# A change to a kernel

A Trainium2 kernel in Tile. Each change is traced through the code before it is run; then its result is given, and at the end why.

## The inputs

From the reference program:

~~~python
D_MODEL = 1024
BATCH = 1
SEQ = 2048
DEPTH = 1
HEAD_DIM = 64
SWA_Q_HEADS = 8
SWA_KV_HEADS = 2
SWA_GROUP = SWA_Q_HEADS // SWA_KV_HEADS
SWA_WINDOW = 128
SB_HEADS = 8
BLOCK = 128
N_EXPERTS = 32
N_GROUPS = 8
EXPERTS_PER_GROUP = N_EXPERTS // N_GROUPS
TOP_K = 2
D_EXPERT = 512
MOE_BLOCK = 128
LN_EPS = 1e-5
DEEPNORM_ALPHA = (2 * DEPTH) ** 0.25
DEEPNORM_BETA = (8 * DEPTH) ** -0.25
PROJ_SIZES = (SWA_Q_HEADS * HEAD_DIM, SWA_KV_HEADS * HEAD_DIM, SWA_KV_HEADS * HEAD_DIM,
              SB_HEADS * HEAD_DIM, SB_HEADS * HEAD_DIM, SB_HEADS * HEAD_DIM,
              D_MODEL, D_MODEL)
VALUE_SLOTS = (2, 5)
kernel_name = "hybrid_swa_stickbreak_groupmoe_deepnorm"
_drawn_inputs = setup_inputs
def setup_inputs(seed: int = 0) -> dict:
    key = jax.random.key(seed)
    ks = jax.random.split(key, 16)
    n_in = sum(PROJ_SIZES)
    col_scale = jnp.concatenate([
        jnp.full((n,), DEEPNORM_BETA if i in VALUE_SLOTS else 1.0, jnp.float32)
        for i, n in enumerate(PROJ_SIZES)])
    d_a = SWA_Q_HEADS * HEAD_DIM
    d_b = SB_HEADS * HEAD_DIM
    nrm = lambda k, shape: jax.random.normal(k, shape, jnp.float32)
    return {
        "x": nrm(ks[0], (BATCH, SEQ, D_MODEL)),
        "w_in": nrm(ks[1], (DEPTH, D_MODEL, n_in)) * (D_MODEL ** -0.5) * col_scale,
        "b_in": 0.02 * nrm(ks[2], (DEPTH, n_in)),
        "attn_sinks": nrm(ks[3], (DEPTH, SWA_Q_HEADS)),
        "w_branch_a": nrm(ks[4], (DEPTH, d_a, D_MODEL)) * (d_a ** -0.5) * DEEPNORM_BETA,
        "w_branch_b": nrm(ks[5], (DEPTH, d_b, D_MODEL)) * (d_b ** -0.5) * DEEPNORM_BETA,
        "w_out": nrm(ks[6], (DEPTH, D_MODEL, D_MODEL)) * (D_MODEL ** -0.5) * DEEPNORM_BETA,
        "ln1_g": 1.0 + 0.02 * nrm(ks[7], (DEPTH, D_MODEL)),
        "ln1_b": 0.02 * nrm(ks[8], (DEPTH, D_MODEL)),
        "w_router": nrm(ks[9], (D_MODEL, N_EXPERTS)) * (D_MODEL ** -0.5),
        "router_bias": 0.01 * nrm(ks[10], (N_EXPERTS,)),
        "w_gate": nrm(ks[11], (DEPTH, N_EXPERTS, D_MODEL, D_EXPERT)) * (D_MODEL ** -0.5),
        "w_up": nrm(ks[12], (DEPTH, N_EXPERTS, D_MODEL, D_EXPERT)) * (D_MODEL ** -0.5) * DEEPNORM_BETA,
        "w_down": nrm(ks[13], (DEPTH, N_EXPERTS, D_EXPERT, D_MODEL)) * (D_EXPERT ** -0.5) * DEEPNORM_BETA,
        "ln2_g": 1.0 + 0.02 * nrm(ks[14], (DEPTH, D_MODEL)),
        "ln2_b": 0.02 * nrm(ks[15], (DEPTH, D_MODEL)),
    }
def setup_inputs(seed=0):
    import zlib
    import numpy as np
    out = dict(_drawn_inputs(seed))
    spreads = {}
    factors = {'b_in': 4.62, 'attn_sinks': 5.38, 'ln2_g': 2.873, 'ln2_b': 2.865}
    for name, (base, spread) in spreads.items():
        noise = np.random.default_rng([zlib.crc32(name.encode()), seed]).standard_normal(out[name].shape)
        drawn = base * np.exp(spread * noise) if base else spread * noise
        out[name] = __import__('jax').numpy.asarray(drawn.astype(out[name].dtype))
    for name, factor in factors.items():
        out[name] = (out[name] * factor).astype(out[name].dtype)
    return out
~~~

## The kernel

This version passes the check below. Parts that the changes do not touch are left out, as marked.

~~~python
import bisect
from contextlib import ExitStack
import numpy as np
import concourse.bass as bass
from concourse.bass import ds
import concourse.tile as tile
from concourse import mybir
from concourse._compat import with_exitstack
F32 = mybir.dt.float32
F32R = mybir.dt.float32r
BF16 = mybir.dt.bfloat16
I32 = mybir.dt.int32
AF = mybir.ActivationFunctionType
OP = mybir.AluOpType
AX = mybir.AxisListType
PSUM = bass.MemoryType.PSUM
T = 2048
D = 1024
KD = 8
HD = 64
HALF = 1024
BLK = 128
NEG = -1.0e30
ROWS = T + 128
CAPB = 192
GRP = (0, 6, 1, 5, 2, 3, 4, 7)
WIDE = (4, 3, 2, 2, 2, 1, 0, 0)
MIX = {4: (0, 1, 2, 3), 3: (0, 3, 1, 2), 2: (0, 2, 1, 3), 1: (1, 0, 2, 3), 0: (0, 1, 2, 3)}
SLOT = [4 * p + r for p in GRP for r in MIX[WIDE[p]]]
BIG = [r < WIDE[p] for p in GRP for r in MIX[WIDE[p]]]
DONE = (1, 3, 5, 7, 9, 11, 14, 16)
NOV = 32
TROW = 33 * ROWS // 128
SYNC = mybir.DependencyInfo(mybir.DependencyClass.Sync, mybir.DependencyReason.DATA)
NOSYNC = mybir.DependencyInfo(mybir.DependencyClass.NoSync, mybir.DependencyReason.DATA)
NPACE = 32 * 48
LEAD = 12.5
LEAD_END = -4.0
ALPHA = 2.0 ** 0.25
EPS = 1e-5
class Layer:
    def __init__(self, ctx, tc, io, scr):
        self.ctx, self.tc, self.nc = ctx, tc, tc.nc
        self.io, self.scr = io, scr
        self.sb = ctx.enter_context(tc.tile_pool(name="sb", bufs=1))
        self.ps = ctx.enter_context(tc.tile_pool(name="ps", bufs=1, space=PSUM))
        self.n = 0
        self.work, self.mark_w, self.mark_i = 0.0, [], []
    BUFS = {"X": 8, "V": 5, "A": 2, "R": 2, "F": 5, "G": 4, "H": 6, "Y": 2, "C": 2, "Z": 3, "B": 4}
    WORDS = {"X": 2048, "V": 2048, "A": 2048, "R": 2056, "F": 1024, "G": 512, "H": 512, "Y": 1024, "C": 256,
             "Z": 1024, "B": 128}
    def t(self, tag, shape, dt=F32, name=None):
        self.n += 1
        w = int(np.prod(shape[1:]))
        assert w <= self.WORDS[tag], (tag, shape)
        return self.sb.tile(shape, dt, name=f"{name or tag}_{self.n}", tag=tag, bufs=self.BUFS[tag])
    def p(self, tag, shape, dt=F32):
        self.n += 1
        return self.ps.tile(shape, dt, name=f"p{tag}_{self.n}", tag=tag, bufs=2)
    def c(self, name, shape, dt=F32, tag=None):
        return self.sb.tile(shape, dt, name=name, tag=tag or name, bufs=1)
    def split(self, src, hi, lo, lo_eng=None):
        nc = self.nc
        nc.scalar.activation(hi, src, AF.Copy)
        (lo_eng or nc.vector).tensor_tensor(lo, src, hi, op=OP.subtract)
    def consts(self):
        nc, io = self.nc, self.io
        ji = self.ji = self.c("ji", [128, 128], I32)
        nc.gpsimd.iota(ji, pattern=[[1, 128]], base=0, channel_multiplier=-1)
        self.ident = self.c("ident", [128, 128])
        nc.vector.tensor_scalar(self.ident, ji, 0.0, None, op0=OP.is_equal)
# ... lines 72 to 74 left out
        nc.vector.tensor_scalar(self.negmask, ji, 0.0, NEG, op0=OP.is_ge, op1=OP.mult)
        self.binT = self.c("binT", [128, 29])
        nc.sync.dma_start(self.binT, io["binT"])
        self.sinks = self.c("sinks", [128, 8])
    def late_consts(self):
        nc, io = self.nc, self.io
        self.bv = self.t("R", [128, 640], F32, "bv")
        nc.sync.dma_start(self.bv, io["bv"].to_broadcast([128, 640]))
        nc.sync.dma_start(self.sinks, io["sinks"].to_broadcast([128, 8]))
        self.ab = self.t("R", [128, 8, 256], F32, "ab")
        nc.sync.dma_start(self.ab, io["alibi"])
    def first_loads(self, j):
        nc = self.nc
        src = self.io["xT"].rearrange("(k p) t -> p k t", p=128)
        wh = self.t("F", [128, KD, 128], F32R, "wh")
        wl = self.t("F", [128, KD, 128], F32R, "wl")
        hi = [self.t("X", [128, 4, 512], F32R, "xh") for _ in range(2)]
        lo = [self.t("X", [128, 4, 512], F32R, "xl") for _ in range(2)]
        for k in range(KD):
            if k % 4 == 0:
                st = self.t("Z", [128, 4, 128], F32, "ws")
                nc.sync.dma_start(st, self.io["w_in"][j][:, k:k + 4])
                self.split(st, wh[:, k:k + 4], wl[:, k:k + 4])
            st = self.t("H", [128, 512], F32, "xs")
# ... lines 99 to 102 left out
    def load_x(self, c):
        nc = self.nc
        hi, lo = [], []
        for q in range(2):
            hi.append(self.t("X", [128, 4, 512], F32R, "xh"))
            lo.append(self.t("X", [128, 4, 512], F32R, "xl"))
        src = self.io["xT"].rearrange("(k p) t -> p k t", p=128)
        for k in range(0, KD, 2):
            st = self.t("Z", [128, 2, 512], F32, "xs")
# ... lines 112 to 115 left out
    def load_w(self, j, tag="F"):
        nc = self.nc
        st = self.t("Z", [128, KD, 128], F32, "ws")
        nc.sync.dma_start(st, self.io["w_in"][j])
        if tag == "F":
            wh = self.t("F", [128, KD, 128], F32R, "wh")
            wl = self.t("F", [128, KD, 128], F32R, "wl")
        else:
            w = self.t(tag, [128, 2, KD, 128], F32R, "w")
            wh, wl = w[:, 0], w[:, 1]
        self.split(st, wh, wl)
        return wh, wl
    def proj(self, ps, w, x, pace=None):
        nc = self.nc
        ins = []
        (wh, wl), (xh, xl) = w, x
        for k in range(KD):
            h, l = xh[k // 4][:, k % 4, :], xl[k // 4][:, k % 4, :]
            ins.append(nc.tensor.matmul(ps, wh[:, k, :], h, start=k == 0, stop=False))
            ins.append(nc.tensor.matmul(ps, wh[:, k, :], l, start=False, stop=False))
            ins.append(nc.tensor.matmul(ps, wl[:, k, :], h, start=False, stop=k == KD - 1))
        if pace is not None:
            for i, q in enumerate(ins):
                f = (pace + i) / NPACE
                at = f * self.work - LEAD + (LEAD - LEAD_END) * f ** 20
                j = bisect.bisect_right(self.mark_w, at) - 1
                if j >= 0:
                    self.tc.add_manual_dep(q.ins, self.mark_i[j].ins.name, NOSYNC, reason="order")
    def qk_tile(self, j, c, x, w):
        nc = self.nc
        ps = self.p("mm", [128, 512])
        self.proj(ps, w, x)
        hi = self.t("G", [128, 512], F32R, "qkh")
        lo = self.t("G", [128, 512], F32R, "qkl")
        b = self.binT[:, j:j + 1]
        nc.scalar.activation(hi, ps, AF.Identity, bias=b)
        nc.vector.scalar_tensor_tensor(lo, ps, b, hi, op0=OP.add, op1=OP.subtract)
        cs = slice(c * 512, (c + 1) * 512)
        nc.sync.dma_start(self.scr["qkh"][j * 128:(j + 1) * 128, cs], hi.bitcast(F32))
        nc.sync.dma_start(self.scr["qkl"][j * 128:(j + 1) * 128, cs], lo.bitcast(F32))
    def v_weights(self, g):
        nc = self.nc
        wv = self.io["w_v"]
        his, los = [], []
        for k0 in (0, 4):
# ... lines 161 to 189 left out
    def load_k(self, row, k0, k1):
        nc = self.nc
        kt = self.t("V", [128, k1 - k0], F32R, "kt")
        nc.sync.dma_start(kt[0:64, :].bitcast(F32), self.scr["qkh"][row:row + 64, k0:k1])
        nc.sync.dma_start(kt[64:128, :].bitcast(F32), self.scr["qkl"][row:row + 64, k0:k1])
        return kt
    def load_v(self, hd, b0, b1):
        vt = self.t("V", [128, b1 - b0, 128], F32R, "vt")
        self.nc.sync.dma_start(vt.bitcast(F32), self.scr["v"][hd, :, b0:b1, :])
        return vt
    def load_q(self, row, q0, q1):
        nc = self.nc
        qt = self.t("V", [128, 2, q1 - q0], F32R, "qt")
        for s, nm in ((0, "qkh"), (1, "qkl")):
            for r in range(2):
                nc.sync.dma_start(qt[r * 64:(r + 1) * 64, s, :].bitcast(F32), self.scr[nm][row:row + 64, q0:q1])
        return qt
    def score(self, z, qt, q0, kt, k0, n, last=True):
        nc = self.nc
        nc.tensor.matmul(z, qt[:, 0, q0:q0 + 128], kt[:, k0:k0 + n], start=True, stop=False)
        return nc.tensor.matmul(z, qt[:, 1, q0:q0 + 128], kt[:, k0:k0 + n], start=False, stop=last)
    def swa(self, half, g, pr):
        nc = self.nc
        b0 = half * 8
# ... lines 214 to 219 left out
        for i in range(8):
# ... lines 221 to 230 left out
            st = self.sb.tile([128, 6, 2], F32, name=f"st{self.n}", tag="st", bufs=4)
# ... lines 232 to 262 left out
    def combine(self, y, o):
        nc = self.nc
        t = self.t("C", [64, 2, 128], F32, "oc")
        nc.scalar.activation(t, o[64:128], AF.Copy)
        return nc.vector.tensor_tensor(y, o[0:64], t, op=OP.add)
    def sb_head(self, half, h):
        nc = self.nc
        b0 = half * 8
# ... lines 271 to 275 left out
        for pj in range(4):
# ... lines 277 to 282 left out
            for c in range(top, -1, -1):
                at = self.t("A", [128, 2, 4, 2, 128], F32R, "at")
                nbs = [min(4, nk - 4 * c) for nk in nks]
                for a in range(2):
# ... lines 287 to 290 left out
                    k0 = c * 512
                    wz = max(w, 256)
                    diag = c == top
                    z = self.p("z", [128, wz])
                    i = self.score(z, qt, (2 * pj + a) * 128, kt, k0, wz, last=not diag)
                    self.work += 2 * max(wz, 256) / 512 * 0.216 + nb * (0.107 + 0.109)
                    self.mark_w.append(self.work)
                    self.mark_i.append(i)
                    if diag:
                        nc.tensor.matmul(z[:, w - 128:w], self.identb, self.negmask, start=False, stop=True)
# ... lines 301 to 304 left out
                    if diag:
                        nc.gpsimd.memset(kp[:, k0 + w:k0 + w + 1], 1.0)
                    init = 1.0 if diag else kp[:, k0 + w:k0 + w + 1]
                    nc.vector.tensor_tensor_scan(kp[:, k0:k0 + w][:, ::-1], z[:, :w][:, ::-1], s[:, :w], init,
                                                 op0=OP.mult, op1=OP.bypass)
                    nc.gpsimd.tensor_tensor(s[:, :w], s[:, :w], kp[:, k0 + 1:k0 + w + 1], op=OP.mult)
                    aT = self.p("aT", [128, nb, 128])
                    for i in range(nb):
                        nc.tensor.transpose(aT[:, i, :], s[:, i * 128:(i + 1) * 128], self.ident)
                    self.split(aT, at[:, 0, :nb, a, :], at[:, 1, :nb, a, :])
                if nbs[0] < nbs[1]:
                    for r in range(2):
                        nc.gpsimd.memset(at[:, r, nbs[1] - 1, 0, :].bitcast(F32), 0.0)
                for i in range(nbs[1] - 1, -1, -1):
                    for r in range(2):
                        nc.tensor.matmul(o, vt[:, 4 * c + i, :], at[:, r, i], start=(c == top and i == nbs[1] - 1 and r == 0),
                                         stop=(c == 0 and i == 0 and r == 1))
            self.combine(ys[:, 2 * (pj % 2):2 * (pj % 2) + 2, :], o)
            if pj % 2 == 1:
                c = half * 2 + pj // 2
                nc.sync.dma_start(self.scr["yT"][512 + h * 64:512 + (h + 1) * 64, c * 512:(c + 1) * 512],
                                  ys.rearrange("p b q -> p (b q)"))
    def gate_tile(self, j, c, x, pace, w):
        nc = self.nc
        ps = self.p("mm", [128, 512])
        self.proj(ps, w, x, pace)
        sg = self.t("G", [128, 512], F32, "sg")
        nc.scalar.activation(sg, ps, AF.Sigmoid, bias=self.binT[:, 13 + j:14 + j])
        nc.sync.dma_start(self.scr["gate"][j * 128:(j + 1) * 128, c * 512:(c + 1) * 512], sg)
    def gates(self, xs, w):
        ws = {(0, 0): w}
        seq = []
        for h in range(2):
            for j in range(0, 16, 2):
                a, b = [(h, j, 0), (h, j, 1)], [(h, j + 1, 0), (h, j + 1, 1)]
                seq += [a[0], b[0], a[1], b[1]] if (h, j) in ((0, 14), (1, 0)) else a + b
        for i, (h, j, ci) in enumerate(seq):
            if (h, j) not in ws:
                ws[h, j] = self.load_w(13 + j)
            self.gate_tile(j, 2 - 2 * h + ci, xs[ci], i * 24, ws[h, j])
            if h == 0 and not any(q[0] == 0 and q[2] == ci for q in seq[i + 1:]):
                xs[ci] = self.load_x(ci)
    def small(self, shape, dt=F32):
        self.n += 1
        return self.sb.tile(shape, dt, name=f"sm_{self.n}", tag="sm" + str(int(np.prod(shape[1:]))),
                            bufs=4 if np.prod(shape[1:]) < 16 else 2 if np.prod(shape[1:]) < 64 else 1)
    def b(self, shape, dt=F32):
        return self.t("B", shape, dt)
    def norm_consts(self, i):
        nc = self.nc
        gb = self.t("V" if i == 1 else "R", [128, 2, D], F32, "gb")
        nc.sync.dma_start(gb[:, 0, :], self.io[f"ln{i}_g"].to_broadcast([128, D]))
        nc.sync.dma_start(gb[:, 1, :], self.io[f"ln{i}_b"].to_broadcast([128, D]))
        return gb
    def rstd(self, var, n=1):
        v = self.nc.vector
        q = (self.small if n < 3 else self.b)([128, 5, n])
        x, hx, w, y = (q[:, i] for i in range(4))
        v.tensor_scalar(x, var, EPS, None, op0=OP.add)
        v.tensor_scalar(y.bitcast(I32), x.bitcast(I32), 1, None, op0=OP.logical_shift_right)
        v.tensor_scalar(hx, var, EPS, 0.5, op0=OP.add, op1=OP.mult)
        v.tensor_scalar(y.bitcast(I32), y.bitcast(I32), -1.0, float(0x5f3759df), op0=OP.mult, op1=OP.add)
        for i in range(3):
            if n == 1:
                v.scalar_tensor_tensor(w, y, hx, y, op0=OP.mult, op1=OP.mult)
            else:
                v.tensor_tensor(w, y, y, op=OP.mult)
                v.tensor_tensor(w, w, hx, op=OP.mult)
            v.scalar_tensor_tensor(y, w, 1.5, y, op0=OP.subtract, op1=OP.mult, reverse0=True)
        return y
    def moments(self, st):
        mv = self.small([128, 2])
        self.nc.vector.bn_aggr(mv, st)
        return mv[:, 0:1], mv[:, 1:2]
    def tail_setup(self):
        nc = self.nc
        io = self.io
# ... lines 382 to 393 left out
        self.rb = self.c("rb", [128, 32])
        nc.sync.dma_start(self.rb, io["rbias"].to_broadcast([128, 32]))
        self.io8 = self.c("io8", [128, 8])
        nc.gpsimd.iota(self.io8, pattern=[[1, 8]], base=-8, channel_multiplier=0, allow_small_or_imprecise_dtypes=True)
        self.tri = self.c("tri", [128, 128], BF16, "negmask")
        nc.vector.tensor_scalar(self.tri, self.ji, 0.0, None, op0=OP.is_gt)
        self.ones = self.c("ones", [128, 128], BF16, "identb")
        nc.vector.memset(self.ones, 1.0)
        self.run = self.c("run", [128, 32], BF16)
        nc.vector.memset(self.run, 0.0)
        self.tok = self.c("tok", [128, 16, 2], I32)
        nc.gpsimd.memset(self.tok, 0)
        nc.gpsimd.iota(self.tok[:, :, 0], pattern=[[128, 16]], base=0, channel_multiplier=1)
        self.irow = self.c("irow", [128, 32])
        nc.gpsimd.iota(self.irow, pattern=[[1, 32]], base=1, channel_multiplier=0, allow_small_or_imprecise_dtypes=True)
        self.icol = self.c("icol", [32, 1])
        nc.gpsimd.iota(self.icol, pattern=[[0, 1]], base=0, channel_multiplier=1, allow_small_or_imprecise_dtypes=True)
        self.lt = self.c("lt", [32, 32])
        nc.vector.tensor_scalar(self.lt, self.ji[0:32, 0:32], 0.0, None, op0=OP.is_lt)
        self.gc = self.c("gc", [128, 96])
        nc.sync.dma_start(self.gc, io["groups"].to_broadcast([128, 96]))
        self.ogs = self.c("ogs", [128, 16, 8], BF16)
        self.grk = self.c("grk", [128, 16], F32, "sinks")
        self.scats = []
        pi = self.t("H", [128, 256], I32, "padi")
        nc.gpsimd.iota(pi, pattern=[[1, 256]], base=0, channel_multiplier=TROW)
        nc.vector.tensor_scalar(pi, pi, 127, None, op0=OP.bitwise_and)
        pad = self.t("H", [128, 256, 2], I32, "pad")
        nc.vector.memset(pad, 0)
        nc.vector.tensor_scalar(pad[:, :, 0], pi, float(T), None, op0=OP.add)
        tv = self.scr["tab"].rearrange("(p r) v -> p r v", r=TROW)
        for i in range(0, TROW, 256):
            n = min(256, TROW - i)
            nc.sync.dma_start(tv[:, i:i + n, :], pad[:, :n, :])
        zz = self.t("Z", [128, D], F32, "zero")
        nc.vector.memset(zz, 0.0)
        nc.sync.dma_start(self.scr["x1"][T:T + 128], zz)
        nc.sync.dma_start(self.scr["y"][T:T + 128], zz)
    def out_weights(self):
        nc = self.nc
        self.woh, self.wol = [], []
        src = self.io["w_out"].rearrange("(k p) n -> p k n", p=128)
        for k0 in range(0, KD, 2):
            wh = self.t("X", [128, 2, D], F32R, "woh")
            wl = self.t("X", [128, 2, D], F32R, "wol")
            for k in range(2):
                st = self.t("Z", [128, D], F32, "wos")
                nc.sync.dma_start(st, src[:, k0 + k, :])
                self.split(st, wh[:, k, :], wl[:, k, :])
            self.woh.append(wh)
            self.wol.append(wl)
    def tail_chunk(self, c):
        nc = self.nc
        cs = slice(c * 512, (c + 1) * 512)
        yh, yl = [], []
        for q in range(2):
            hi = self.t("V", [128, 4, 512], F32R, "yh")
            lo = self.t("V", [128, 4, 512], F32R, "yl")
            m = 1 if c else 2
            for k in range(0, 4, m):
                st = self.t("H" if m == 1 else "Z", [128, m, 512], F32, "yst")
                r = (q * 4 + k) * 128
                nc.sync.dma_start(st, self.scr["yT"][r:r + m * 128, cs].rearrange("(k p) t -> p k t", p=128))
                self.split(st, hi[:, k:k + m, :], lo[:, k:k + m, :])
            yh.append(hi)
            yl.append(lo)
        if c == 0:
            self.out_weights()
        mh = [self.t("A", [128, 4, 512], F32R, "mh") for _ in range(2)]
        ml = [self.t("R", [128, 4, 512], F32R, "ml") for _ in range(2)]
        for n in range(8):
# ... lines 465 to 470 left out
            for q in range(2):
# ... lines 472 to 477 left out
                r = (q * 8 + n) * 128
                nc.sync.dma_start(g, self.scr["gate"][r:r + 128, cs])
                nc.vector.tensor_tensor(g, ps, g, op=OP.mult)
                ms.append(g)
            nc.gpsimd.tensor_tensor(ms[0], ms[0], ms[1], op=OP.add)
            self.split(ms[0], mh[n // 4][:, n % 4, :], ml[n // 4][:, n % 4, :])
        def rows(g0, g1):
            aff = self.t("C", [128, g1 - g0, 32])
            for tb in range(g0, g1):
                self.tail_rows(c, tb, mh, ml, aff[:, tb - g0, :])
            return g0, g1, aff
        def route(g0, g1, aff):
            nc.scalar.activation(aff, aff, AF.Sigmoid)
            self.route(c * 4 + g0, g1 - g0, aff, c == 3 and g1 == 4)
        if c < 3:
            route(*rows(0, 4))
        else:
            for g in ((0, 1), (1, 3), (3, 4)):
                route(*rows(*g))
    def tail_rows(self, c, tb, mh, ml, aff):
        nc = self.nc
        rows = slice(c * 512 + tb * 128, c * 512 + (tb + 1) * 128)
        z = self.t("Z", [128, D], F32, "z")
        nc.sync.dma_start(z, self.io["x"][rows])
        st = self.small([128, 2, 6])
        ts = slice(tb * 128, (tb + 1) * 128)
# ... lines 504 to 515 left out
        for nh in range(2):
            ns = slice(nh * 512, (nh + 1) * 512)
            nc.vector.scalar_tensor_tensor(z[:, ns], z[:, ns], mean, self.gb[:, 0, ns], op0=OP.subtract, op1=OP.mult)
        lg = self.logits(z, "mm" if c == 3 else "o")
        r = self.rstd(var)
        for h, q in ((0, self.bwr), (32, aff)):
            nc.vector.scalar_tensor_tensor(aff, lg[:, h:h + 32], r, q, op0=OP.mult, op1=OP.add)
        if c == 3:
            nc.scalar.activation(z, z, AF.Copy, scale=r)
            nc.gpsimd.tensor_tensor(z, z, self.gb[:, 1], op=OP.add)
        else:
            for nh in range(2):
                ns = slice(nh * 512, (nh + 1) * 512)
                nc.vector.scalar_tensor_tensor(z[:, ns], z[:, ns], r, self.gb[:, 1, ns], op0=OP.mult, op1=OP.add)
        nc.sync.dma_start(self.scr["x1"][rows], z)
        nc.scalar.activation(z, z, AF.Copy, scale=ALPHA)
        nc.sync.dma_start(self.scr["y"][rows], z)
    def logits(self, z, tag):
        nc = self.nc
# ... lines 535 to 548 left out
        return lg
    def route(self, b0, n, aff, last):
        nc = self.nc
        v = nc.vector
# ... lines 553 to 556 left out
        cmp = self.t("H", [128, m, 4, 4], F32, "cmp")
        nc.gpsimd.memset(cmp.rearrange("p m i j -> p m (i j)")[:, :, ::5], 0.0)
        for i in range(4):
            if i:
# ... lines 561 to 565 left out
        v.tensor_reduce(cnt, cmp, axis=AX.X, op=OP.add)
# ... lines 567 to 593 left out
        v.tensor_reduce(sm, ex, axis=AX.X, op=OP.add)
# ... lines 595 to 605 left out
        v.scalar_tensor_tensor(dst, i2, float(ROWS), r2, op0=OP.mult, op1=OP.add)
# ... lines 607 to 668 left out
        inc, exc, base = (k[:, 2].rearrange("p (i g) -> p i g", g=8)[:, i] for i in range(3))
# ... lines 670 to 677 left out
        v.tensor_reduce(rank, m, axis=AX.X, op=OP.add)
        v.tensor_tensor(o, self.gc[:, 72:80, None].to_broadcast(sh), rank[:, None, :].to_broadcast(sh), op=OP.is_equal)
        v.tensor_tensor(m, o, tok[:, None, :].to_broadcast(sh), op=OP.mult)
        v.tensor_reduce(cnt, m, axis=AX.X, op=OP.add)
# ... lines 682 to 706 left out
    def overflow_list(self):
        nc = self.nc
        v = nc.vector
        w = self.b([32, 3, 32])
        n, inc, exc = (w[:, i] for i in range(3))
        x = self.b([32, 4, 32])
        a, m, b, junk = (x[:, i] for i in range(4))
        ni = self.t("C", [32, 32], I32)
        cap = self.gc[0:32, 32:64]
        v.tensor_tensor(a, self.srt[:, 1], cap, op=OP.subtract)
        v.tensor_scalar(a, a, 0.0, 127.0, op0=OP.max, op1=OP.add)
        v.tensor_copy(ni, a)
        v.tensor_scalar(ni, ni, 7, None, op0=OP.logical_shift_right)
        v.tensor_copy(n, ni)
        v.tensor_tensor_scan(inc, n, n, 0.0, op0=OP.add, op1=OP.bypass)
        v.tensor_tensor(exc, inc, n, op=OP.subtract)
        self.ovn = self.c("ovn", [1, 2], I32)
        v.tensor_copy(self.ovn[:, 0:1], inc[0:1, 31:32])
        v.tensor_tensor(self.late[:, 1:2], self.late[:, 0:1], inc[0:1, 31:32], op=OP.add)
        v.tensor_scalar(self.ovn[:, 1:2], self.late[:, 1:2], 1.0, 16.0, op0=OP.min, op1=OP.mult)
        v.tensor_scalar(m, exc, self.icol, None, op0=OP.is_le)
        v.scalar_tensor_tensor(m, inc, self.icol, m, op0=OP.is_gt, op1=OP.mult)
        v.scalar_tensor_tensor(b, exc, -128.0, cap, op0=OP.mult, op1=OP.add)
        r = self.small([32, 6])
        v.scalar_tensor_tensor(junk, m, 1.0, self.srt[:, 0], op0=OP.mult, op1=OP.mult, accum_out=r[:, 0:1])
        v.scalar_tensor_tensor(junk, m, 1.0, b, op0=OP.mult, op1=OP.mult, accum_out=r[:, 1:2])
        v.scalar_tensor_tensor(r[:, 2:3], self.icol, 128.0, r[:, 1:2], op0=OP.mult, op1=OP.add)
        v.tensor_scalar(r[:, 3:4], r[:, 0:1], 1.0, float(ROWS), op0=OP.add, op1=OP.mult)
        v.tensor_tensor(r[:, 4:5], r[:, 2:3], r[:, 3:4], op=OP.add)
        v.tensor_scalar(r[:, 5:6], r[:, 4:5], float(33 * ROWS - 128), None, op0=OP.min)
        po = self.p("o", [1, 2, 32])
        nc.tensor.matmul(po[:, 0], r[:, 0:1], self.ident[0:32, 0:32], start=True, stop=True)
        nc.tensor.matmul(po[:, 1], r[:, 5:6], self.ident[0:32, 0:32], start=True, stop=True)
        self.ove = self.c("ove", [1, 2, NOV], I32)
        v.tensor_copy(self.ove, po)
    def prep(self, e, row, big):
        nc = self.nc
        S = {"e": e, "w": []}
        tb = [self.sb.tile([q, 2], I32, name=f"tb{self.n}_{q}", tag="tb", bufs=8) for q in (128, 64)[:1 + big]]
        self.n += 1
        S["read"] = nc.sync.dma_start(tb[0], self.scr["tab"][ds(row, 128)])
        if big:
            S["read"] = nc.sync.dma_start(tb[1], self.scr["tab"][ds(row + 128, 64)])
        S["tb"] = tb
        xr = []
        for i, q in enumerate((128, 64)[:len(tb)]):
            xg = self.t("Z", [q, D], F32, "xg")
            S["gather"] = nc.gpsimd.indirect_dma_start(
                out=xg, out_offset=None, in_=self.scr["x1"],
                in_offset=bass.IndirectOffsetOnAxis(ap=tb[i][:, 0:1], axis=0))
            xr.append(xg)
        xt = self.t("A", [128, 2, KD, 128], F32R, "xt")
        for q in range(2):
            pt = self.p("aT", [128, 4, 128])
            for k in range(4):
                nc.tensor.transpose(pt[:, k, :], xr[0][:, (q * 4 + k) * 128:(q * 4 + k + 1) * 128], self.ident)
            self.split(pt, xt[:, 0, q * 4:(q + 1) * 4, :], xt[:, 1, q * 4:(q + 1) * 4, :])
        S["xt"] = xt
        if big:
            x3 = self.x3s[:, self.turn % 2]
            self.turn += 1
            pt = self.p("aT", [128, KD, 64])
            for k in range(KD):
                nc.tensor.transpose(pt[:, k, :], xr[1][:, k * 128:(k + 1) * 128], self.ident[0:64, 0:64])
            self.split(pt, x3[:, :, 0, :], x3[:, :, 1, :])
            S["x3"] = x3
        return S
    def weights(self, name, e, i, lo_eng=None, after=None, sync=True):
        nc = self.nc
        st = self.t("V", [128, 2048], F32, "ws")
        d = nc.sync.dma_start(st, self.io[name][ds(e, 1), :, i * 2048:(i + 1) * 2048].rearrange("o p n -> p (o n)"))
        if after is not None:
            self.tc.add_manual_dep(d.ins, after.ins.name, SYNC if sync else NOSYNC, reason="order")
        wh = self.t("X", [128, 2, 2, 512], F32R, "wh")
        wl = self.t("X", [128, 2, 2, 512], F32R, "wl")
        self.split(st, wh.rearrange("p a b n -> p (a b n)"), wl.rearrange("p a b n -> p (a b n)"), lo_eng)
        return wh, wl
    def gate_up(self, S):
        nc = self.nc
        big = "x3" in S
        ps = [self.p("mm", [128, 512]) for _ in range(2)]
        p3 = [self.p("z", [128, 512]) for _ in range(2)] if big else None
        for c in range(4):
            wh, wl = S["w"][c] if c < len(S["w"]) else self.weights("w_gu", S["e"], c)
            for kk in range(2):
                k = 2 * c + kk
                a, z = k == 0, k == KD - 1
                xh, xl = S["xt"][:, 0, k, :], S["xt"][:, 1, k, :]
                for u in range(2):
                    nc.tensor.matmul(ps[u], xh, wh[:, kk, u, :], start=a, stop=False)
                for u in range(2):
                    nc.tensor.matmul(ps[u], xl, wh[:, kk, u, :], start=False, stop=False)
                if big:
                    x3 = S["x3"][:, k].rearrange("p a b -> p (a b)")
                    for u in range(2):
                        nc.tensor.matmul(p3[u], x3, wh[:, kk, u, :], start=a, stop=False)
                    for u in range(2):
                        nc.tensor.matmul(p3[u], x3, wl[:, kk, u, :], start=False, stop=z)
                for u in range(2):
                    nc.tensor.matmul(ps[u], xh, wl[:, kk, u, :], start=False, stop=z)
        S["ps"], S["p3"] = ps, p3
    def hidden(self, S):
        nc = self.nc
        h = self.t("H", [128, 512], F32, "h")
        nc.scalar.activation(h, S["ps"][0], AF.Silu)
        nc.vector.tensor_tensor(h, h, S["ps"][1], op=OP.mult)
        if S["p3"]:
            gu = []
            for u in range(2):
                t = self.t("H", [64, 512], F32, "gu")
                nc.scalar.activation(t, S["p3"][u][64:128], AF.Copy)
                nc.vector.tensor_tensor(t, S["p3"][u][0:64], t, op=OP.add)
                gu.append(t)
            nc.scalar.activation(gu[0], gu[0], AF.Silu)
            nc.vector.scalar_tensor_tensor(gu[0], gu[0], S["tb"][1][:, 1:2].bitcast(F32), gu[1], op0=OP.mult, op1=OP.mult)
        ht = self.t("F", [128, 2, 4, 128], F32R, "ht")
        pt = self.p("aT", [128, 4, 128])
        for k in range(4):
            nc.tensor.transpose(pt[:, k, :], h[:, k * 128:(k + 1) * 128], self.ident)
        self.split(pt, ht[:, 0], ht[:, 1])
        S["ht"] = ht
        if S["p3"]:
            h3 = self.t("G", [128, 4, 2, 64], F32R, "h3")
            pt = self.p("aT", [128, 4, 64])
            for k in range(4):
                nc.tensor.transpose(pt[:, k, :], gu[0][:, k * 128:(k + 1) * 128], self.ident[0:64, 0:64])
            self.split(pt, h3[:, :, 0, :], h3[:, :, 1, :])
            S["h3"] = h3
    def down(self, S):
        nc = self.nc
        big = "h3" in S
        ws = [self.weights("w_dn", S["e"], c) for c in range(2)]
        g = S["tb"][0][:, 1:2].bitcast(F32)
        y = self.t("F", [128, D], F32, "y")
        y3 = self.t("Y", [64, D], F32, "y3") if big else None
        for nh in range(2):
            ns = slice(nh * 512, (nh + 1) * 512)
            po = self.p("o", [128, 512])
            for f in range(4):
                wh, wl = (w[:, f % 2, nh, :] for w in ws[f // 2])
                nc.tensor.matmul(po, S["ht"][:, 0, f, :], wh, start=f == 0, stop=False)
                nc.tensor.matmul(po, S["ht"][:, 1, f, :], wh, start=False, stop=False)
                nc.tensor.matmul(po, S["ht"][:, 0, f, :], wl, start=False, stop=f == 3)
            nc.scalar.activation(y[:, ns], po, AF.Copy, scale=g)
            if big:
                p3 = self.p("o", [128, 512])
                for f in range(4):
                    wh, wl = (w[:, f % 2, nh, :] for w in ws[f // 2])
                    h3 = S["h3"][:, f].rearrange("p a b -> p (a b)")
                    nc.tensor.matmul(p3, h3, wh, start=f == 0, stop=False)
                    nc.tensor.matmul(p3, h3, wl, start=False, stop=f == 3)
                nc.scalar.activation(y3[:, ns], p3[64:128], AF.Copy)
                nc.vector.tensor_tensor(y3[:, ns], p3[0:64], y3[:, ns], op=OP.add)
        for t, yy in zip(S["tb"], (y, y3)):
            nc.gpsimd.indirect_dma_start(out=self.scr["y"], out_offset=bass.IndirectOffsetOnAxis(ap=t[:, 0:1], axis=0),
                                         in_=yy, in_offset=None, compute_op=OP.add)
    def fence(self, i):
        m = self.nc.gpsimd.memset(self.small([128, 1]), 0.0)
        self.tc.add_manual_dep(m.ins, i.ins.name, NOSYNC, reason="order")
        return m
    def experts(self):
        nc = self.nc
        def expert(i):
            return nc.sync.value_load(self.eid[0:1, i:i + 1], min_val=0, max_val=31)
        def start(i, e=None):
            e = expert(i) if e is None else e
            return self.prep(e, e * ROWS + ROWS, BIG[i])
        self.gb = self.norm_consts(2)
        self.x3s, self.turn = self.t("R", [128, 2, KD, 2, 64], F32R, "x3"), 0
        e = expert(0)
        w = [self.weights("w_gu", e, 0, after=self.fence(self.scats[-1]))]
        cur, nxt, old = start(0, e), start(1), None
        w.append(self.weights("w_gu", e, 1, after=nxt["read"], sync=False))
        w.append(self.weights("w_gu", e, 2, after=self.fence(nxt["gather"])))
        cur["w"] = w
        when = {}
        for q, (b0, b1) in enumerate(zip((0,) + DONE, DONE)):
            for b in range(b0, b1):
                when.setdefault(4 * q + 5 + 2 * (b - b0) if q < 6 else 4 * q + 5 + b - b0, []).append(b)
        for i in range(32):
            if i:
                nxt = start(i + 1) if i < 31 else None
            rows = [self.norm_load(b) for b in when.get(i, ())]
            self.gate_up(cur)
            self.hidden(cur)
            for r in rows:
                self.norm_rows(r, "D")
            if old is not None:
                self.down(old)
            old, cur = cur, nxt
            if i == 1:
                self.token_list()
            if i == 8:
                self.overflow_list()
        self.down(old)
        rows = [self.norm_load(b) for b in (14, 15)]
        for r, how in zip(rows, "DA"):
            self.norm_rows(r, how)
    def norm_load(self, b):
        z = self.t("Y", [128, D], F32, "fz")
        at = bass.IndirectOffsetOnAxis(ap=self.lst[:, b, 0:1], axis=0)
        self.nc.gpsimd.indirect_dma_start(out=z, out_offset=None, in_=self.scr["y"], in_offset=at)
        return z, at
    def norm_rows(self, r, how):
        z, at = r
        self.norm(z, how)
        self.nc.gpsimd.indirect_dma_start(out=self.io["out"], out_offset=at, in_=z, in_offset=None)
    def norm(self, x, how):
        nc = self.nc
        g, b = self.gb[:, 0, :], self.gb[:, 1, :]
        if how == "D":
            st = self.small([128, 2, 6])
            for h in range(2):
                nc.vector.bn_stats(st[:, h, :], x[:, h * 512:(h + 1) * 512])
            mean, var = self.moments(st)
            rs = self.rstd(var)
            nc.vector.scalar_tensor_tensor(x, x, mean, g, op0=OP.subtract, op1=OP.mult)
            nc.vector.scalar_tensor_tensor(x, x, rs, b, op0=OP.mult, op1=OP.add)
            return
        y = self.t("F", [128, D], F32, "fy")
        sm = self.small([128, 5])
        nc.scalar.activation(y, x, AF.Copy, accum_out=sm[:, 0:1])
        nc.vector.tensor_scalar(sm[:, 1:2], sm[:, 0:1], -1.0 / D, None, op0=OP.mult)
        nc.scalar.activation(y, x, AF.Square, bias=sm[:, 1:2], accum_out=sm[:, 2:3])
        nc.vector.tensor_scalar(sm[:, 3:4], sm[:, 2:3], 1.0 / D, None, op0=OP.mult)
        rs = self.rstd(sm[:, 3:4])
        nc.vector.tensor_tensor(sm[:, 4:5], sm[:, 1:2], rs, op=OP.mult)
        nc.scalar.activation(x, x, AF.Identity, bias=sm[:, 4:5], scale=rs)
        nc.vector.tensor_tensor(x, x, g, op=OP.mult)
        nc.vector.tensor_tensor(x, x, b, op=OP.add)
    def finish(self, out):
        nc, tc = self.nc, self.tc
        n = nc.values_load(self.ovn[0:1, 0:1], min_val=0, max_val=NOV)
        again = nc.values_load(self.ovn[0:1, 1:2], min_val=0, max_val=16)
        with tc.For_i(0, n, 1) as i:
            e = nc.sync.value_load(self.ove[0:1, 0, ds(i, 1)], min_val=0, max_val=31)
            r = nc.sync.value_load(self.ove[0:1, 1, ds(i, 1)], min_val=0, max_val=33 * ROWS - 128)
            S = self.prep(e, r, False)
            self.gate_up(S)
            self.hidden(S)
            self.down(S)
        with tc.For_i(0, again, 1) as i:
            z = self.t("Y", [128, D], F32, "fz")
            nc.sync.dma_start(z, self.scr["y"][ds(i * 128, 128)])
            self.norm(z, "D")
            nc.sync.dma_start(out[ds(i * 128, 128)], z)
def scratch(nc, kind="Internal"):
    d = {}
    for name, shape, dt in (
            ("qkh", [1664, T], F32), ("qkl", [1664, T], F32), ("v", [10, 128, 16, 128], F32),
            ("yT", [1024, T], F32), ("gate", [2048, T], F32), ("tab", [33 * ROWS, 2], I32), ("list", [T, 2], I32),
            ("x1", [T + 128, D], F32), ("y", [T + 128, D], F32)):
        d[name] = nc.dram_tensor("scr_" + name, shape, dt, kind=kind).ap()
    return d
@with_exitstack
def layer_kernel(ctx, tc, io, scr, stop=None):
    L = Layer(ctx, tc, io, scr)
    w, x0 = L.first_loads(4)
    ws = {4: w}
    for half in range(2):
        ca, cb = 2 * half, 2 * half + 1
        ws[0] = ws.get(0) or L.load_w(0)
        if half == 0:
            ws[1] = L.load_w(1, "V")
            L.consts()
            xs = [x0, L.load_x(1)]
            L.late_consts()
            early = (4, 0, 1)
        else:
            xs = [x0, L.load_x(cb)]
            early = (4, 0)
        for ci in range(2):
            for j in early:
                L.qk_tile(j, ca + ci, xs[ci], ws[j])
        def tile(j):
            w = ws.get(j) or L.load_w(j)
            L.qk_tile(j, ca, xs[0], w)
            L.qk_tile(j, cb, xs[1], w)
# ... lines 985 to 987 left out
        ws = {2: L.load_w(2)}
        wv = L.v_weights(0)
        L.v_part(0, ca, xs[0], wv)
        L.v_part(0, cb, xs[1], wv)
        L.swa(half, 0, 0)
        L.swa(half, 0, 1)
# ... lines 994 to 998 left out
        for j in range(5, 13):
            tile(j)
        ws = {4: L.load_w(4)} if half == 0 else {13: L.load_w(13)}
        wv = L.v_weights(1)
        L.v_part(1, ca, xs[0], wv)
        if half == 0:
            x0 = L.load_x(2)
        L.v_part(1, cb, xs[1], wv)
        if half == 0:
            L.swa(half, 1, 0)
# ... lines 1009 to 1019 left out
        L.tail_chunk(c)
    if stop == "C":
        return
    L.experts()
    L.finish(io["out"])
def host_inputs(inputs):
    g = lambda n: np.asarray(inputs[n])
    x = g("x")[0]
    w = g("w_in")[0]
    b = g("b_in")[0]
    qk = [(0, 512), (512, 640), (768, 1280), (1280, 1792), (2304, 3328), (3328, 4352)]
    cols = np.concatenate([np.arange(a, e) for a, e in qk])
    vcols = np.concatenate([np.arange(640, 768), np.arange(1792, 2304)])
    wq = w[:, cols].reshape(8, 128, 29, 128).transpose(2, 1, 0, 3)
    wv = w[:, vcols].reshape(8, 128, 2, 320).transpose(1, 2, 0, 3)
    i = np.arange(128)[:, None]
    j = np.arange(256)[None, :]
    dist = (i + 128 - j).astype(np.float32)
    ok = (dist >= 0) & (dist < 128)
    al = np.stack([np.where(ok, -np.float32(2.0 ** -(h + 1)) * dist, np.float32(NEG)) for h in range(8)], 1)
    grp = np.zeros((1, 96), np.float32)
    grp[0, 0:32] = SLOT
    grp[0, 64:72] = 7 - np.arange(8)
    grp[0, 72:80] = GRP
    grp[0, 80:88] = 256 * np.array(DONE)
    grp[0, 32:64] = np.where(BIG, CAPB, 128)
    d = {
        "groups": grp, "xT": x.T, "w_in": wq, "w_v": wv, "binT": b[cols].reshape(29, 128).T, "bv": b[vcols][None],
        "sinks": g("attn_sinks"), "alibi": al.astype(np.float32), "x": x,
        "w_br": np.stack([g("w_branch_a")[0], g("w_branch_b")[0]]).reshape(2, 4, 128, 8, 128).transpose(3, 2, 0, 1, 4),
        "w_out": g("w_out")[0], "w_router": g("w_router"), "rbias": g("router_bias")[None],
        "ln1_g": g("ln1_g"), "ln1_b": g("ln1_b"), "ln1_bT": g("ln1_b").reshape(8, 128).T, "ln2_g": g("ln2_g"), "ln2_b": g("ln2_b"),
        "w_gu": np.stack([g("w_gate")[0], g("w_up")[0]], 2).reshape(32, 8, 128, 2, 512).transpose(0, 2, 1, 3, 4)
        .reshape(32, 128, 8192),
        "w_dn": g("w_down")[0].reshape(32, 4, 128, 1024).transpose(0, 2, 1, 3).reshape(32, 128, 4096),
    }
    return {k: np.ascontiguousarray(v) for k, v in d.items()}
def kernel(**inputs):
    import concourse.bacc as bacc
    from concourse.bass_utils import run_bass_kernel_spmd
    nc = bacc.Bacc("TRN2", target_bir_lowering=False, num_devices=1)
    arrays, io = {}, {}
    for name, a in host_inputs(inputs).items():
        arrays["in_" + name] = a
        io[name] = nc.dram_tensor("in_" + name, a.shape, mybir.dt.from_np(a.dtype), kind="ExternalInput").ap()
    io["out"] = nc.dram_tensor("out_0", [T, D], F32, kind="ExternalOutput").ap()
    with tile.TileContext(nc, schedule_with_timeline_sim=True) as tc:
        layer_kernel(tc, io, scratch(nc))
    r = run_bass_kernel_spmd(nc, [arrays], core_ids=[0])
    return r.results[0]["out_0"].reshape(1, T, D)
~~~

## The check

Each version is built for the chip and then run in the instruction-level simulator with its race detector on. The run must end, and the outputs must be finite and agree with the reference within bounds. A version can fail by a data race, a semaphore race, a deadlock, NaN or inf, wrong values, a read of memory that it has not written, or a refusal by the build. The simulator fills memory that was never written with NaN and refuses most reads of bytes that still belong to an earlier tile. Tile gives a tile its slot at its first write; tiles of one tag take their slots in the order in which the code first writes them, while other ready work may be reordered; a deadlock over slots is found when the kernel is built. The race detector takes semaphore waits and drains, with what follows from them, as order. Queue order serves between TensorE's matmuls and transposes, except in the row-tile case below; on another engine it does not order a compute instruction's write after an earlier compute instruction's read, whatever the distance. It also counts as data races, when nothing orders them, two engines on one PSUM bank and 32-partition quadrant, reads included; two matmuls from different row tiles of one tiling mode into one bank and quadrant; and two Pool instructions in which different Q7 cores both read or both write the same 16 partitions, the cores being counted from each operand's start partition. A wait on an engine's compute instruction covers its earlier compute instructions. Most reads of SBUF or PSUM bytes last written under another tensor's name are refused, padding included.

## Change 1, to the kernel above

~~~diff
--- before.py
+++ after.py
@@ -23,14 +23,21 @@
 NEG = -1.0e30
 ROWS = T + 128
 CAPB = 192
-GRP = (0, 6, 1, 5, 2, 3, 4, 7)
+GRP = (0, 6, 1, 7, 2, 5, 3, 4)
 WIDE = (4, 3, 2, 2, 2, 1, 0, 0)
-MIX = {4: (0, 1, 2, 3), 3: (0, 3, 1, 2), 2: (0, 2, 1, 3), 1: (1, 0, 2, 3), 0: (0, 1, 2, 3)}
-SLOT = [4 * p + r for p in GRP for r in MIX[WIDE[p]]]
-BIG = [r < WIDE[p] for p in GRP for r in MIX[WIDE[p]]]
-DONE = (1, 3, 5, 7, 9, 11, 14, 16)
+MIX = (((0, 0), (6, 0), (0, 1), (6, 1), (0, 2), (6, 2), (0, 3), (6, 3)),
+       ((1, 0), (7, 0), (7, 1), (1, 1), (7, 2), (1, 2), (1, 3), (7, 3)),
+       ((2, 0), (5, 1), (2, 1), (2, 2), (5, 0), (2, 3), (5, 2), (5, 3)),
+       ((3, 0), (3, 2), (3, 1), (3, 3)),
+       ((4, 0), (4, 2), (4, 1), (4, 3)))
+SLOT = [4 * p + r for m in MIX for p, r in m]
+BIG = [r < WIDE[p] for m in MIX for p, r in m]
+PART = [p for m in MIX for p, _ in m]
+STAGE = [i for i, m in enumerate(MIX) for _ in m]
+DONE = (3, 7, 11, 13, 16)
+NEED = (0, 3, 3, 7, 7, 11, 13, 16)
 NOV = 32
-TROW = 33 * ROWS // 128
+PADS = 8 * 192
 SYNC = mybir.DependencyInfo(mybir.DependencyClass.Sync, mybir.DependencyReason.DATA)
 NOSYNC = mybir.DependencyInfo(mybir.DependencyClass.NoSync, mybir.DependencyReason.DATA)
 NPACE = 32 * 48
@@ -415,20 +422,12 @@
         self.ogs = self.c("ogs", [128, 16, 8], BF16)
         self.grk = self.c("grk", [128, 16], F32, "sinks")
         self.scats = []
-        pi = self.t("H", [128, 256], I32, "padi")
-        nc.gpsimd.iota(pi, pattern=[[1, 256]], base=0, channel_multiplier=TROW)
-        nc.vector.tensor_scalar(pi, pi, 127, None, op0=OP.bitwise_and)
-        pad = self.t("H", [128, 256, 2], I32, "pad")
-        nc.vector.memset(pad, 0)
-        nc.vector.tensor_scalar(pad[:, :, 0], pi, float(T), None, op0=OP.add)
-        tv = self.scr["tab"].rearrange("(p r) v -> p r v", r=TROW)
-        for i in range(0, TROW, 256):
-            n = min(256, TROW - i)
-            nc.sync.dma_start(tv[:, i:i + n, :], pad[:, :n, :])
+        nc.sync.dma_start(self.scr["tab"].rearrange("(p r) v -> p (r v)", p=128), io["pads"])
         zz = self.t("Z", [128, D], F32, "zero")
         nc.vector.memset(zz, 0.0)
-        nc.sync.dma_start(self.scr["x1"][T:T + 128], zz)
-        nc.sync.dma_start(self.scr["y"][T:T + 128], zz)
+        for i in range(T, T + PADS, 128):
+            nc.sync.dma_start(self.scr["x1"][i:i + 128], zz)
+            nc.sync.dma_start(self.scr["y"][i:i + 128], zz)
     def out_weights(self):
         nc = self.nc
         self.woh, self.wol = [], []
@@ -857,9 +856,20 @@
                     nc.tensor.matmul(p3, h3, wl, start=False, stop=f == 3)
                 nc.scalar.activation(y3[:, ns], p3[64:128], AF.Copy)
                 nc.vector.tensor_tensor(y3[:, ns], p3[0:64], y3[:, ns], op=OP.add)
+        new = []
         for t, yy in zip(S["tb"], (y, y3)):
-            nc.gpsimd.indirect_dma_start(out=self.scr["y"], out_offset=bass.IndirectOffsetOnAxis(ap=t[:, 0:1], axis=0),
-                                         in_=yy, in_offset=None, compute_op=OP.add)
+            st = nc.gpsimd.indirect_dma_start(out=self.scr["y"], out_offset=bass.IndirectOffsetOnAxis(ap=t[:, 0:1], axis=0),
+                                              in_=yy, in_offset=None, compute_op=OP.add)
+            if "slot" in S:
+                for part, o in self.sums:
+                    if part != PART[S["slot"]]:
+                        self.tc.declare_no_dep(st.ins, o.ins, reason="rows of another group")
+                for o in self.reads:
+                    self.tc.declare_no_dep(st.ins, o.ins, reason="rows of another group")
+                for o in new:
+                    self.tc.declare_no_dep(st.ins, o.ins, reason="rows of another token")
+                new.append(st)
+        self.sums += [(PART[S["slot"]], o) for o in new]
     def fence(self, i):
         m = self.nc.gpsimd.memset(self.small([128, 1]), 0.0)
         self.tc.add_manual_dep(m.ins, i.ins.name, NOSYNC, reason="order")
@@ -870,7 +880,9 @@
             return nc.sync.value_load(self.eid[0:1, i:i + 1], min_val=0, max_val=31)
         def start(i, e=None):
             e = expert(i) if e is None else e
-            return self.prep(e, e * ROWS + ROWS, BIG[i])
+            S = self.prep(e, e * ROWS + ROWS, BIG[i])
+            S["slot"] = i
+            return S
         self.gb = self.norm_consts(2)
         self.x3s, self.turn = self.t("R", [128, 2, KD, 2, 64], F32R, "x3"), 0
         e = expert(0)
@@ -879,14 +891,16 @@
         w.append(self.weights("w_gu", e, 1, after=nxt["read"], sync=False))
         w.append(self.weights("w_gu", e, 2, after=self.fence(nxt["gather"])))
         cur["w"] = w
+        self.sums, self.reads, self.rows = [], [], []
         when = {}
-        for q, (b0, b1) in enumerate(zip((0,) + DONE, DONE)):
+        for q, (b0, b1) in enumerate(zip((0,) + DONE[:-1], DONE[:-1])):
+            last = max(i for i in range(32) if STAGE[i] == q)
             for b in range(b0, b1):
-                when.setdefault(4 * q + 5 + 2 * (b - b0) if q < 6 else 4 * q + 5 + b - b0, []).append(b)
+                when.setdefault(last + 3 + (2 if q < 3 else 1) * (b - b0), []).append((q, b))
         for i in range(32):
             if i:
                 nxt = start(i + 1) if i < 31 else None
-            rows = [self.norm_load(b) for b in when.get(i, ())]
+            rows = [self.norm_load(b, q) for q, b in when.get(i, ())]
             self.gate_up(cur)
             self.hidden(cur)
             for r in rows:
@@ -899,18 +913,26 @@
             if i == 8:
                 self.overflow_list()
         self.down(old)
-        rows = [self.norm_load(b) for b in (14, 15)]
-        for r, how in zip(rows, "DA"):
+        rows = [self.norm_load(b, 4, t) for b, t in zip(range(DONE[-2], 16), "YYZ")]
+        for r, how in zip(rows, "ADD"):
             self.norm_rows(r, how)
-    def norm_load(self, b):
-        z = self.t("Y", [128, D], F32, "fz")
+    def norm_load(self, b, stage, tag="Y"):
+        z = self.t(tag, [128, D], F32, "fz")
         at = bass.IndirectOffsetOnAxis(ap=self.lst[:, b, 0:1], axis=0)
-        self.nc.gpsimd.indirect_dma_start(out=z, out_offset=None, in_=self.scr["y"], in_offset=at)
+        g = self.nc.gpsimd.indirect_dma_start(out=z, out_offset=None, in_=self.scr["y"], in_offset=at)
+        done = {PART[i] for i in range(32) if STAGE[i] <= stage}
+        for part, o in self.sums:
+            if part not in done:
+                self.tc.declare_no_dep(g.ins, o.ins, reason="rows of another group")
+        self.reads.append(g)
         return z, at
     def norm_rows(self, r, how):
         z, at = r
         self.norm(z, how)
-        self.nc.gpsimd.indirect_dma_start(out=self.io["out"], out_offset=at, in_=z, in_offset=None)
+        st = self.nc.gpsimd.indirect_dma_start(out=self.io["out"], out_offset=at, in_=z, in_offset=None)
+        for o in self.rows:
+            self.tc.declare_no_dep(st.ins, o.ins, reason="rows of another token")
+        self.rows.append(st)
     def norm(self, x, how):
         nc = self.nc
         g, b = self.gb[:, 0, :], self.gb[:, 1, :]
@@ -955,7 +977,7 @@
     for name, shape, dt in (
             ("qkh", [1664, T], F32), ("qkl", [1664, T], F32), ("v", [10, 128, 16, 128], F32),
             ("yT", [1024, T], F32), ("gate", [2048, T], F32), ("tab", [33 * ROWS, 2], I32), ("list", [T, 2], I32),
-            ("x1", [T + 128, D], F32), ("y", [T + 128, D], F32)):
+            ("x1", [T + PADS, D], F32), ("y", [T + PADS, D], F32)):
         d[name] = nc.dram_tensor("scr_" + name, shape, dt, kind=kind).ap()
     return d
 @with_exitstack
@@ -1041,10 +1063,14 @@
     grp[0, 0:32] = SLOT
     grp[0, 64:72] = 7 - np.arange(8)
     grp[0, 72:80] = GRP
-    grp[0, 80:88] = 256 * np.array(DONE)
+    grp[0, 80:88] = 256 * np.array(NEED)
     grp[0, 32:64] = np.where(BIG, CAPB, 128)
+    pads = np.zeros((33 * ROWS, 2), np.int32)
+    r = np.arange(33 * ROWS)
+    pads[:, 0] = T + (np.maximum(r // ROWS, 1) - 1) // 4 * 192 + r % ROWS % 192
+    pads = pads.reshape(128, -1)
     d = {
-        "groups": grp, "xT": x.T, "w_in": wq, "w_v": wv, "binT": b[cols].reshape(29, 128).T, "bv": b[vcols][None],
+        "groups": grp, "pads": pads, "xT": x.T, "w_in": wq, "w_v": wv, "binT": b[cols].reshape(29, 128).T, "bv": b[vcols][None],
         "sinks": g("attn_sinks"), "alibi": al.astype(np.float32), "x": x,
         "w_br": np.stack([g("w_branch_a")[0], g("w_branch_b")[0]]).reshape(2, 4, 128, 8, 128).transpose(3, 2, 0, 1, 4),
         "w_out": g("w_out")[0], "w_router": g("w_router"), "rbias": g("router_bias")[None],
~~~

### Trace

1. Hunks in order.
 - Constants: `GRP` reordered; `MIX` is now five stages of (part, rank) pairs; `SLOT`, `BIG`, `PART`, `STAGE` derived from it; `DONE` has five entries; `NEED` is new; `PADS = 1536`; `TROW` removed.
 - tail_setup: the pad table comes by one DMA from `io["pads"]`; zero rows of `x1` and `y` grow to 1536.
 - `down`: scatters into `scr["y"]` get `declare_no_dep` against `self.sums`, `self.reads` and `new`.
 - `start` sets `S["slot"]`; `experts` creates the three lists and a new `when` schedule; the final blocks use tags "YYZ" with "ADD".
 - `norm_load` and `norm_rows` declare absent dependencies; the scratch shapes and `host_inputs` follow.

2. Slots. Stage lengths in `MIX` are 8, 8, 8, 4, 4, so `SLOT`, `BIG`, `PART` and `STAGE` have 32 entries: slots 0–7 are stage 0, 8–15 stage 1, 16–23 stage 2, 24–27 stage 3, 28–31 stage 4. Every part has four ranks exactly once: 0 and 6; 1 and 7; 2 and 5; 3; 4. `GRP = (0, 6, 1, 7, 2, 5, 3, 4)` matches that order. `NEED = (0, 3, 3, 7, 7, 11, 13, 16)` per position gives 3 after parts 0 and 6, 7 after 1 and 7, 11 after 2 and 5, 13 after 3, 16 after 4, in agreement with `DONE`. How `gc[:, 80:88]` is compared lies in left-out lines.

3. Pad table. `33 * ROWS` = 33·2176 = 71808 rows, 561 per partition, so `pads.reshape(128, -1)` is [128, 1122] int32, and `"(p r) v -> p (r v)"` is [128, 1122] too. Largest pad: region 32 gives (32−1)//4·192 = 1344, plus 191, plus 2048 = 3583, below T + 1536 = 3584. The zero loop writes 12 chunks of 128 rows, 2048 through 3583. Every pad row is therefore initialised in `x1` and `y`. `zz` is [128, 1024], within tag Z's 1024 words.

4. Duplicates in one scatter. The Trainium skill's page on DMA says that a repeated index in one accumulating scatter keeps one addend. Expert rows start at `e * ROWS + ROWS`, so the first read covers residues 0–127 and the second 128–191; all are distinct mod 192. Real tokens appear once per expert. The two scatters of one expert are made independent through `new`, and their row sets are disjoint by the same count. An overflow read of 128 consecutive rows inside one region stays distinct as well.

5. Scatters of different parts. Could two unordered scatters hit one pad row? The pad block is chosen by `(r // ROWS - 1) // 4`, which is expert id // 4, the real group, with 192 rows each. Scatters of the same `part` keep their order because of `if part != PART[S["slot"]]`. Whether slots of a part always hold one group's experts depends on sort_experts, which is left out; `SLOT = 4 * p + r` fits that arrangement.

6. Reads against scatters. `for o in self.reads` frees a scatter from every earlier gather. At iteration i the loads come before `self.down(old)`, which handles slot i−1; downs through slot i−2 are traced by then. Stage 0 loads begin at 7 + 3 = 10, with downs through slot 8 issued, so all stage-0 scatters precede the gather and stay ordered before it, since their parts are in `done`. Later scatters belong to later parts. This holds provided the counts reach `NEED`, which left-out lines test.

7. `finish`. `S` from `prep` there has no "slot"; does `PART[S["slot"]]` raise KeyError? `new` is empty, so the comprehension never evaluates its element. This closes at `if "slot" in S:`.

8. The `when` schedule, run by hand. `DONE[:-1]` = (3, 7, 11, 13), zipped with (0, 3, 7, 11, 13), gives block ranges 0–2, 3–6, 7–10, 11–12 for q = 0..3.
 - q = 0, last = 7, step 2: blocks 0, 1, 2 at i = 10, 12, 14.
 - q = 1, last = 15, step 2: blocks 3–6 at 18, 20, 22, 24.
 - q = 2, last = 23, step 2 because `2 if q < 3 else 1`: block 7 at 26, block 8 at 28, block 9 at 30, block 10 at 32.
 - q = 3, last = 27, step 1: blocks 11 and 12 at 30 and 31.

9. Is i = 32 ever visited? The loop is `for i in range(32)`, ending at 31, and `when.get(i, ())` is the only reader. After it, `range(DONE[-2], 16)` is 13, 14, 15. Block 10 is therefore never loaded, normalised or scattered. In the old schedule q = 5 had blocks 9 and 10 at 25 and 27, and q = 6 ended at 31, so nothing was dropped there.

10. Is anything else writing those 128 tokens? `io["out"]` is written only by `norm_rows` (via `self.lst[:, b, 0:1]`) and by the second loop in `finish`. That loop runs `again` times, from `self.late[:, 1:2]` with `min(..., 1) * 16`: 16 trips if some count was late or an overflow entry exists, otherwise zero. `late[:, 0:1]` comes from left-out lines and the data. With no lateness and no overflow, the fast path for which the block list exists, the loop does not run. The 128 output rows listed in block 10 then stay unwritten, and the simulator fills unwritten memory with NaN.

11. Remaining places. At i = 30 two Y tiles are live (blocks 9 and 11); both are normalised before `down` takes `y3`, so bufs = 2 suffices. The end uses Y, Y, Z. `self.rows` drops order between output scatters of different blocks, whose tokens differ. How the builder keeps older writers after `declare_no_dep` is not shown and carries no weight here.

12. Weighing. Pads, parts and orders close on the printed lines; the missing block 10 is definite at build time. It would be masked only if the fallback loop ran for these inputs. No kernel instruction reads the unwritten rows, so the expected first sign is non-finite values in the output, ahead of a finite mismatch should the output buffer have been zero-filled. Forecast: NaN in the 128 rows that block 10 lists.

Verdict before the run: it produces NaN or inf (chance of passing: 7 in 100).

### Result

The version produced NaN or inf.

~~~text
output 0 (1, 2048, 1024): relative error nan (under 2e-2 is asked for); farthest at (0, 6, 0): nan for -3.041050910949707; 131072 of 2097152 elements are not finite
~~~

## Trying a fix

Steps 8 and 9 found it: `2 if q < 3 else 1` puts block 10 at i = 32, which `range(32)` never reaches. The message's 131072 non-finite elements are 128 rows times 1024 columns, exactly one block; (0, 6, 0) lies in one such row. All four stage-2 blocks need iterations below 32.

~~~diff
--- before.py
+++ after.py
@@ -897,5 +897,5 @@
             last = max(i for i in range(32) if STAGE[i] == q)
             for b in range(b0, b1):
-                when.setdefault(last + 3 + (2 if q < 3 else 1) * (b - b0), []).append((q, b))
+                when.setdefault(last + 3 + (2 if q < 2 else 1) * (b - b0), []).append((q, b))
         for i in range(32):
             if i:
~~~

Stage 2 now loads blocks 7 to 10 at 26 to 29, and stage 3 keeps 30 and 31, so all sixteen blocks are written once, one per iteration. At 26 the scatters through slot 24 are already traced, so stage 2's are complete in order. Each iteration needs one Y tile before `down`, within two buffers. The remaining risk is a finite mismatch or a race around `declare_no_dep` that the NaN concealed; the count of exactly one block makes that less likely. Chance of passing: 88 in 100.

The patched version passed the check.

The run confirms that the `when` schedule and the closing rows together reach every block once stage 2 steps by one; the patched version was not run on a chip. The patch cures the fault. Not all sixteen blocks come one per iteration, though: blocks 0 to 12 do, and the closing rows write 13 to 15 after the loop. Nor did block 10 have to fall below 32: the closing rows could have named it instead. It gives up the two-iteration spacing between blocks 7 to 10, and with it the pairing of blocks 9 and 11 at 30; the `declare_no_dep` lines stay. The printed code shows no other block outside the loop and the closing rows.

## Why change 1 failed

When the `finish` loop makes no trips, a block is written only if its key in `when` lies in `range(32)` or the closing rows name it; that rule is the code's own arithmetic. Before the change the old schedule also made keys past 31, 33 and 34, but the closing `(14, 15)` covered their blocks.

On a chip (not run) the code would equally leave those rows unwritten whenever the `finish` loop makes no trips, so the output would hold whatever was there before.

The trace in hindsight. The forecast was right; steps 8 and 9 decided it and hold. Step 10 left open whether `again` is zero, since `late` is computed in left-out lines; the non-finite rows settle that the `finish` loop did not rescue block 10. Steps 2, 5 and 6 rested partly on left-out lines (the use of `NEED`, the group order of slots), and step 11 left the builder's handling of `declare_no_dep` open; the patched version keeps those lines, so the check accepts them on these inputs.

To carry over. When a change rewrites a table that maps work to loop trips, list every key it produces, compare the largest with the loop's last trip, and check that loop and epilogue together cover every block.
